# A change to a kernel

A Trainium2 kernel in raw Bass. Each change is traced through the code before it is run; then its result is given, and at the end why.

## The inputs

From the reference program:

~~~python
D_MODEL = 1024
BATCH = 1
SEQ = 256
DEPTH = 2
N_A_LAYERS = DEPTH // 2
N_B_LAYERS = DEPTH - N_A_LAYERS
CONV_WIDTH = 31
DIFF_HEADS = 8
DIFF_HEAD_DIM = 64
DIFF_V_DIM = 2 * DIFF_HEAD_DIM
ROT_DIM = DIFF_HEAD_DIM // 4
ROPE_THETA = 500000.0
Q_BLOCK = 128
MEM_TOKENS = 256
MEM_HEADS = 4
MEM_HEAD_DIM = D_MODEL // MEM_HEADS
FFN_HIDDEN = -(-(8 * D_MODEL) // (3 * 256)) * 256
RMS_EPS = 1e-6
LN_EPS = 1e-5
SUBLN_EPS = 1e-5
DEPTH_2 = 1
HEAD_DIM = 64
N_HEADS = D_MODEL // HEAD_DIM
NSA_HEADS = N_HEADS // 2
SWA_HEADS = N_HEADS - NSA_HEADS
NSA_KV = 2
NSA_GROUP = NSA_HEADS // NSA_KV
SWA_KV = 2
SWA_GROUP = SWA_HEADS // SWA_KV
MIX_WIDTH = (NSA_HEADS + SWA_HEADS) * HEAD_DIM
SWA_WINDOW = 128
NSA_WINDOW = 512
CMP_LEN = 32
CMP_STRIDE = 16
CMP_HIDDEN = 256
SLC_BLOCK = 64
SLC_TOPK = 16
NSA_BRANCHES = 3
BAND_QBLOCK = 128
SLC_QCHUNK = 64
D_FF = 2816
CONV_WIDTH_2 = 3
ROPE_THETA_2 = 10000.0
NEG = -1e30
BIG = 1e9
IN_WIDTH = int(sum(IN_SIZES))
def setup_inputs(seed=0):
    out = dict(first_inputs(seed))
    for name, value in second_inputs(seed + 1).items():
        if name != "x":
            out[name + "_2"] = value
    return out
def setup_inputs(seed=0):
    import zlib
    import numpy as np
    out = dict(_drawn_inputs(seed))
    spreads = {}
    factors = {'norm_mix': 3.047,
     'norm_mem': 8.0,
     'conv_b_pw1': 4.466,
     'conv_ln_b': 3.877,
     'kv_norm': 3.374,
     'diff_lambda_q1': 3.781,
     'diff_lambda_k1': 5.542,
     'diff_lambda_q2': 2.847,
     'diff_lambda_k2': 5.1,
     'diff_subln_g': 3.686,
     'swa_sinks_2': 4.062,
     'conv_b_2': 3.345}
    for name, (base, spread) in spreads.items():
        noise = np.random.default_rng([zlib.crc32(name.encode()), seed]).standard_normal(out[name].shape)
        drawn = base * np.exp(spread * noise) if base else spread * noise
        out[name] = __import__('jax').numpy.asarray(drawn.astype(out[name].dtype))
    for name, factor in factors.items():
        out[name] = (out[name] * factor).astype(out[name].dtype)
    return out
~~~

## The kernel

This version passes the check below. Parts that the changes do not touch are left out, as marked.

~~~python
import concourse.bass as bass
from concourse import mybir
from contextlib import ExitStack, contextmanager
import math
import numpy as np
F32 = mybir.dt.float32
F32R = mybir.dt.float32r
BF16 = mybir.dt.bfloat16
I32 = mybir.dt.int32
U32 = mybir.dt.uint32
ALU = mybir.AluOpType
ACT = mybir.ActivationFunctionType
AX_X = mybir.AxisListType.X
P = 128
D = 1024
S = 256
NT = S // P
DC = D // P
FF = 2816
FC = FF // P
KC = 8
MB = 256
# ... lines 23 to 43 left out
PLAN = [
# ... lines 45 to 52 left out
T0, G0, L0 = {}, {}, {}
# ... lines 54 to 59 left out
NTILES = {n: t for n, t, _ in PLAN}
# ... lines 61 to 82 left out
class Chain:
    def __init__(self, eng, sem):
        self.eng, self.sem, self.base, self.k, self.i, self.per = eng, sem, 0, 0, None, 0
    def link(self, ins):
        self.wait(self.mark(ins))
        return ins
# ... lines 89 to 93 left out
        at = self.base + k
        self.eng.wait_ge(self.sem, at if self.i is None else self.i * self.per + at)
    @contextmanager
    def loop(self, n, per, start=0):
        self.base += self.k
        self.k = 0
        if n - start == 1:
            yield start
            assert self.k == per, (self.k, per)
            self.base += per
        else:
            with self.eng.Fori(start, n) as i:
                self.i, self.per = i, per
                self.base -= start * per
                yield i
                assert self.k == per, (self.k, per)
                self.i = None
            self.base += n * per
        self.k = 0
@contextmanager
def loop(eng, n, start=0):
    if n - start == 1:
        yield start
    else:
        with eng.Fori(start, n) as i:
            yield i
class Steps:
    def __init__(self, sem, steps):
        self.sem, self.first, self.n = sem, {}, dict(steps)
        total = 0
        for name, n in steps:
            self.first[name] = total
            total += n
    def at(self, name, k=None):
        return self.first[name] + (self.n[name] if k is None else k)
def build(nc, weights, consts, x_in, mem_in, positions, out):
    ctx = ExitStack()
    with ctx:
        def sb(name, shape, dt=F32, where=ctx):
            return where.enter_context(nc.sbuf_tensor(name, shape, dt))
        def sem(name):
            return ctx.enter_context(nc.semaphore(name))
        raw = [sb(f"raw{j}", [P, KC, MB]) for j in range(2)]
        whi = [sb(f"whi{j}", [P, KC, MB], F32R) for j in range(2)]
        wlo = [sb(f"wlo{j}", [P, KC, MB], F32R) for j in range(2)]
# ... lines 139 to 152 stand in the diff
        cst = sb("cst", [P, NCONST + DC])
        R = sb("R", [P, S])
        TG, TU = sb("TG", [P, 2, S + 2]), sb("TU", [P, 2, S + 2])
        SG = sb("SG", [P, 2, S])
        E = sb("E", [P, 3, 2, S])
        PT = sb("PT", [P, 2, 2 * S])
        rope_c, rope_s = sb("rope_c", [P, S]), sb("rope_s", [P, S])
        ones = sb("ones", [P, P])
        rt = sb("rt", [P, 4, 16])
        nw = sb("nw", [P, 3, S])
        mx, nb, rs = (sb(n, [P, 2, 4]) for n in ("mx", "nb", "rs"))
        mx_c, rs_c = sb("mx_c", [P, 2, 8]), sb("rs_c", [P, 2, 8])
        sk, ske = sb("skm", [P, 2, 2]), sb("ske", [P, 2, 2])
        lam, gsub = sb("lamt", [P, 4]), sb("gsub", [P, 1])
        gates = sb("gates", [P, NT, 24])
        HCm = sb("HCm", [P, 2, 2, 2, 32])
        KCm, VCm = sb("KCm", [P, 16]), sb("VCm", [P, P])
# ... lines 170 to 182 stand in the diff
        products = SQ[:, 0:8, :], A[:, 18:22, :]
        SQF = MKV[:, 8:16, :]
        RF = rope_c[:, :]
        cos_r, sin_r = nw[:, 0, :], nw[:, 1, :]
        chunk_sum = nw[:, 0, :]
        EC = TG[:, :, :].rearrange("p a b -> p (a b)")[:, 0:256].rearrange("p (m u k) -> p m u k", m=2, u=8)
        PC = SG[:, :, :].rearrange("p a b -> p (a b)").rearrange("p (t m c k) -> p t m c k", t=2, m=2, c=4)
# ... lines 190 to 193 left out
        sums_of = sb("sums_of", [P, 3, NT, 4])
        total = sb("total", [P, NT])
        SUMS = {"post2": 0, "fpre2": 1, "fpost2": 2}
        acc = [ctx.enter_context(nc.psum_tensor(f"acc{j}", [P, 2, S], F32)) for j in range(2)]
        sc = ctx.enter_context(nc.psum_tensor("sc", [P, 4, 2 * S], F32))
        tp = ctx.enter_context(nc.psum_tensor("tp", [P, 2 * S], F32))
        st = ctx.enter_context(nc.psum_tensor("st", [P, 2 * S], F32))
        tap_sums = sc[:, 0, 0:S], sc[:, 1, 0:S]
        turned_of = [PT, MEM[:, 0:4, :].rearrange("p (b a) s -> p b (a s)", b=2)]
        halves = lambda bank: bank.rearrange("p (a b) -> p a b", a=2)
        late_part = {2: halves(sc[:, 2, :]), 3: halves(sc[:, 3, :])}
# ... lines 205 to 210 stand in the diff
        raw_loaded = [sem(f"raw_loaded{j}") for j in range(2)]
        cst_loaded, mem_loaded, pos_loaded = (sem(n) for n in ("cst_loaded", "mem_loaded", "pos_loaded"))
        x_loaded = [sem(f"x_loaded{p}") for p in range(4)]
        head_loaded = [sem(f"head_loaded{p}") for p in range(3)]
        hi_head, lo_head = sem("hi_head"), sem("lo_head")
        ones_ready = sem("ones_ready")
# ... lines 217 to 220 left out
        tile_done, acc_free = sem("tile_done"), sem("acc_free")
        s_given, s_taken, s_sq, s_h = sem("given"), sem("taken"), sem("sq_ready"), sem("h_ready")
# ... lines 223 to 298 left out
        def nsa_units():
            units = []
            for n, c in enumerate((4, 5, 6, 7)):
                for qt in range(NT):
                    nk = (qt + 1) * P
                    u = dict(kind="swa", scale=NSA_SCALE, keys=nk, group=n, slot=Q_SLOT + c, S=[], T=[], PV=[], qt=qt, c=c,
                             last=qt == NT - 1)
# ... lines 306 to 319 left out
            for n, c in enumerate((0, 1, 2, 3)):
                for qt in range(NT):
                    units.append(dict(kind="nsa", scale=NSA_SCALE, keys=(qt + 1) * P, group=4 + n, slot=Q_SLOT + c, qt=qt, c=c,
                                      last=qt == NT - 1))
# ... lines 324 to 341 left out
        def _(sp):
# ... lines 343 to 356 left out
            def behind_split(first, end, done=1):
                with sp.Fori(first // 2 + done, end // 2 + 1) as i:
                    for j in range(2):
                        sp.wait_ge(lo_dve, 2 * i + (j - 1 - (first - split_before(first))))
                        load(i, j)
            def behind_whole(first, end):
                with sp.Fori(first // 2 + 1, end // 2 + 1) as i:
                    for j in range(2):
                        sp.wait_ge(tile_done, 2 * i + (j - 1))
# ... lines 366 to 372 left out
            sp.wait_ge(tile_done, T0["pw1"] + 8)
# ... lines 374 to 376 left out
            for j in range(2):
                sp.wait_ge(tile_done, T0["memv"] + 4 + j + 1)
# ... lines 379 to 381 left out
            sp.wait_ge(tile_done, T0["diffq"] + 4)
# ... lines 383 to 393 left out
        def _(pool):
            pc = Chain(pool, pool_chain)
            with pc.loop(DC + 2, 4, 2) as i:
                for b in range(2):
# ... lines 398 to 403 left out
                    first, second = products[b][:, 0:1, :], products[b][:, 1:2, :]
                    if b == 0:
                        pool.tensor_tensor(out=batch_sum, in0=first, in1=second, op=ALU.add).then_inc(prod_used, 1)
                    else:
                        pc.link(pool.tensor_tensor(out=first, in0=first, in1=second, op=ALU.add))
                        pool.wait_ge(prod_used, i)
                        pool.wait_ge(conv_done, i - 1)
                        pool.tensor_tensor(out=pool_sum, in0=batch_sum, in1=first, op=ALU.add).then_inc(conv_share, 1)
                        pool.wait_ge(conv_share, i)
            pool.wait_ge(s_sq, sq.at("memo0"))
            pool.memset(E[:, :, :, :], 0.0).then_inc(turned_zero, 1)
        @block.tensor
        def _(pe):
            ident = C("ident")
            def three(dst, w, wl, x, xl, first, last):
# ... lines 419 to 424 stand in the diff
                if part == 0:
                    pe.wait_ge(mem_loaded, 2 * 16)
                    pe.wait_ge(raw_loaded[k % 2], 16 * ((T0["memk1"] + k) // 2 + 1))
                    if k:
                        pe.wait_ge(late_free, k)
                m = part // 2
                for c in range(4 * (part % 2), 4 * (part % 2) + 4):
                    mm = pe.matmul(acc[1][:, m, :], raw[k % 2][:, c, m * P:(m + 1) * P], MEM[:, c, :],
                                   start=c == 0, stop=c == KC - 1)
                if part == 3:
                    mm.then_inc(tile_done, 1)
            def whole(j, name, i, per, k, turned=False, src=None, between=None):
# ... lines 437 to 442 left out
                pe.wait_ge(acc_free, per * i + (G0[name] + k + 1))
                for m in range(2):
# ... lines 445 to 447 left out
                    for c in range(KC):
                        w, x = src[:, c, :], MEM[:, c, :]
                        mm = pe.matmul(acc[j][:, m, :], x[:, o] if turned else w[:, o], w if turned else x,
                                       start=c == 0, stop=c == KC - 1)
                mm.then_inc(tile_done, 1)
            def columns(j, xhi, xlo, m, ks=range(KC), turned=False, first=True, last=True, to=None, width=MB):
                o = slice(m * P, (m + 1) * P)
                for k in ks:
                    w, wl, x, xl = whi[j][:, k, :], wlo[j][:, k, :], xhi[:, k, :], xlo[:, k, :]
                    a, z = first and k == ks[0], last and k == ks[-1]
                    dst = (acc[j] if to is None else to)[:, m, :]
                    if turned:
                        n = slice(0, width)
                        mm = three(dst[:, n], x[:, o], xl[:, o], w[:, n], wl[:, n], a, z)
# ... lines 462 to 467 stand in the diff
                if source is not None:
                    start = 1
                    if name != "pw1":
                        tile_in(L0[name])
                    if not norm_name:
                        pe.wait_ge(acc_free, G0[name] + 1)
                    if h.n[source] == 4:
                        for p in range(4):
                            if before_pair:
                                before_pair(p)
                            pe.wait_ge(s_h, h.at(source, p + 1))
                            if name == "pw1":
                                if p < 3:
                                    pe.wait_ge(lo_head, p + 1)
                                else:
                                    tile_in(L0[name])
                            for m in range(2):
                                mm = columns(0, xhi, xlo, m, range(2 * p, 2 * p + 2), first=p == m == 0, last=p == 3 and m == 1, to=to)
                    else:
                        pe.wait_ge(s_h, h.at(source))
                        for m in range(2):
                            mm = columns(0, xhi, xlo, m, to=to)
                    mm.then_inc(tile_done, 1)
# ... lines 491 to 499 left out
                    pe.wait_ge(acc_free, G0[name] + 2)
                    columns(1, xhi, xlo, 0)
                    columns(1, xhi, xlo, 1).then_inc(tile_done, 1)
# ... lines 503 to 508 left out
                for begin, end in spans:
                  if begin == end:
                      continue
                  with loop(pe, end, begin) as i:
                    for j in range(2):
                        tile_in(2 * i + (L0[name] + j))
                        pe.wait_ge(acc_free, 2 * i + (G0[name] + j + (0 if norm_name and begin == 1 and j == 0 else 1)))
                        for m in range(2):
                            mm = columns(j, xhi, xlo, m, turned=turned)
                        mm.then_inc(tile_done, 1)
            def down(name, source, turned=False):
                def group(i, g, follow=False):
                    pe.wait_ge(acc_free, 2 * i + (G0[name] + g + 1))
                    for part in range(3):
                        j = (3 * g + part) % 2
                        ks = range(8 * part, min(8 * part + 8, FC))
                        tile_in(6 * i + (L0[name] + 3 * g + part))
                        for some in (ks[:4], ks[4:]):
                            if follow:
                                pe.wait_ge(s_h, h.at(source, some[-1] // 2 + 1))
# ... lines 529 to 542 stand in the diff
                for g in range(2):
                    group(1, g)
            def norm_stats(name, src=SQ, ready=None, chunks=DC):
                if N0[name] > 0:
                    pe.wait_ge(st_used, N0[name])
                for k in range(chunks):
                    if ready:
# ... lines 550 to 552 left out
            def to_tokens(name):
                pe.wait_ge(st_used, N0[name] + 1)
                pe.wait_ge(acc_free, G0[{"attn1": "diffk", "pre2": "win"}[name]] + 3)
# ... lines 556 to 558 left out
            def group_stats(name, g):
# ... lines 560 to 566 left out
                for tt in range(NT):
                    col = 2 * columns_of(slot) + tt
# ... lines 569 to 613 left out
            def attention(name, steps={}, between={}, between_step=None):
# ... lines 615 to 617 left out
                for s in range(len(units) + 3):
# ... lines 619 to 658 left out
                    if s >= 3 and units[s - 3]["kind"] != "cmp":
# ... lines 660 to 662 left out
                        pe.wait_ge(acc_free, g + (1 if "mem" in name else 2))
# ... lines 664 to 684 left out
            with loop(pe, 2) as i:
                for j in range(2):
                    whole(j, "memk", i, 2, j)
            def value_tile(k, between=None):
                whole(k % 2, "memv", 0, 8, k, turned=True, src=held[k % 2] if k >= 6 else None, between=between)
            def ln_mean():
                pe.wait_ge(st_used, N0["ln_mu"])
                pe.wait_ge(chunks_summed, 1)
                pe.matmul(st[:, 0:S], ones[:, :], chunk_sum, start=True, stop=True).then_inc(stat_ready, 1)
            def ln_spread():
                pe.wait_ge(ln_joined, 3)
                norm_stats("ln_var", chunks=2)
            for k in range(5):
                value_tile(k)
# ... lines 699 to 711 stand in the diff
                    break
                stage("diffk", Hhi, Hlo, source="down0", norm_name="attn1")
                stage("diffq", H2hi, H2lo)
                to_tokens("attn1")
                stage("diffv", Hhi, Hlo, turned=True)
                pe.wait_ge(acc_free, G0["attn_diff"] + 2)
                pe.wait_ge(rot_used, ROT0["win"])
                attention("attn_diff", between={0: (0, 0), 1: (0, 1), 2: (0, 2), 3: (0, 3), 5: (1, 0), 7: (1, 1), 9: (1, 2), 11: (1, 3),
                                                13: (2, 0), 15: (2, 1), 17: (2, 2), 18: (2, 3)},
                          between_step=late_keys)
                for part in range(4):
                    late_keys(3, part)
# ... lines 724 to 730 stand in the diff
            columns(0, Hhi, Hlo, 0).then_inc(tile_done, 1)
            tile_in(L0["win"] + 7)
            pe.wait_ge(acc_free, G0["win"] + 8)
            for m in range(2):
                mm = columns(1, Hhi, Hlo, m)
            mm.then_inc(tile_done, 1)
            to_tokens("pre2")
            tile_in(L0["winv"])
            pe.wait_ge(acc_free, G0["winv"] + 1)
            for m in range(2):
                mm = columns(0, Hhi, Hlo, m, turned=True, width=WIDTHS[SWA_VALUES])
            mm.then_inc(tile_done, 1)
            def hidden_part(n):
                kv, j = n // 2, (T0["cmp"] + n) % 2
                if n % 2 == 0:
                    pe.wait_ge(s_h, h.at("z", kv + 1))
                    if kv:
                        pe.wait_ge(mix_out, 1)
                    else:
                        pe.wait_ge(acc_free, G0["win"] + 8 + 2)
# ... lines 751 to 755 left out
                mm.then_inc(tile_done, 1)
            def sparse_values(m):
# ... lines 758 to 761 left out
                if m:
                    mm.then_inc(tile_done, 1)
# ... lines 764 to 794 left out
            def swa_part(n):
                if n == 0:
                    pe.wait_ge(s_h, h.at("outn", 4))
# ... lines 798 to 807 left out
            def nsa_part(t):
                if t < 2:
                    pe.wait_ge(exp_done, LAST_UNIT + 1)
                elif t == 2:
                    pe.wait_ge(acc_free, G0["wout"] + 2)
                else:
                    pe.wait_ge(pt_ready, LAST_UNIT + 1)
                if t == 0:
                    pe.wait_ge(s_h, h.at("outn"))
                heads_part(t, (0, 1, 2, 3), out_sums[t]).then_inc(tile_done, 1)
# ... lines 818 to 822 left out
            def turn_x(p):
                if p < 2:
                    pe.wait_ge(acc_free, G0["wout"] + p + 3)
# ... lines 826 to 848 left out
            pe.wait_ge(acc_free, G0["wout"] + 2 + 3)
# ... lines 850 to 853 left out
        def _(act):
            ac = Chain(act, act_chain)
            def split(load, j, done=None, between=None, width=MB):
                act.wait_ge(raw_loaded[j], load)
                if done is not None:
                    act.wait_ge(tile_done, done)
                act.activation(whi[j][:, 0:HALF, 0:width], raw[j][:, 0:HALF, 0:width], ACT.Copy).then_inc(hi_out, 1)
                if between:
                    between()
                act.activation(whi[j][:, HALF:KC, 0:width], raw[j][:, HALF:KC, 0:width], ACT.Copy).then_inc(hi_out, 1)
            def out_weight_half(t, half):
                tt = T0["wout"] + t
                k = slice(half * HALF, (half + 1) * HALF)
                if not half:
                    act.wait_ge(raw_loaded[t % 2], 16 * (tt // 2 + 1))
                    act.wait_ge(tile_done, T0["wins"] + 1)
# ... lines 870 to 875 left out
            def acc_out(name, g):
                act.wait_ge(acc_free, g + (G0[name] + 3))
# ... lines 878 to 883 left out
            def pair(t, c):
                return t[:, bass.ds(c, 2), :] if not isinstance(c, int) else t[:, c:c + 2, :]
# ... lines 886 to 891 left out
            def last_down():
                for t in range(4):
                    i, ks = t // 2, range(3 * (t % 2), 3 * (t % 2) + 3)
# ... lines 895 to 902 left out
                    act.wait_ge(tile_done, T0["down2"] + 3 * t + 3)
# ... lines 904 to 908 left out
            def residual(name, per, outs):
                for start, stop in [(0, 2)]:
                    with loop(act, stop, start) as i:
                        for g in range(2):
# ... lines 913 to 915 left out
                            ks = range(g * per // 2, (g + 1) * per // 2)
                            def parts():
# ... lines 918 to 928 left out
                                act.activation(pair(SQ, c), pair(src, c), ACT.Square).then_inc(s_sq, 1)
# ... lines 930 to 947 left out
            def as_it_is(name, k):
                at, n = ROT_SLOT[name] + 2 * k, rot_chunks(name, k)
                act.wait_ge(tile_done, T0[name] + k + 1)
                src = first_acc if k == 0 and name != "diffq" else acc[k % 2][:, :, :]
                act.activation(A[:, at:at + n, :], src[:, 0:n, :], ACT.Copy).then_inc(acc_free, 1)
            def partners(name, k):
                n, at, every, chunks = ROT0[name] + k, ROT_SLOT[name] + 2 * k, APART[name], rot_chunks(name, k)
                act.wait_ge(acc_free, G0[name] + k + 3)
# ... lines 956 to 962 left out
            def late_keys(k):
                act.wait_ge(tile_done, T0["memk1"] + k + 1)
                act.activation(pair(MKV, DC + 2 * k), acc[1][:, :, :], ACT.Copy).then_inc(late_free, 1)
            def ffn(name, func):
                conv = name == "up2"
                src = E[:, 1, :, :] if conv else TU[:, :, 2:2 + S]
                def hidden(i):
                    act.wait_ge(s_given, 2 * i + given.at(name, 2) if conv else i + given.at(name, 1))
                    act.activation(pair(FH, 2 * i), src, ACT.Copy).then_inc(s_taken, 1)
                def tap(i, j, src):
                    def first():
# ... lines 974 to 999 left out
            def attention(name, steps={}):
# ... lines 1001 to 1021 left out
                for s in range(len(units) + 5):
# ... lines 1023 to 1051 left out
                    if s >= 5 and units[s - 5]["last"]:
                        g = units[s - 5]["group"]
                        acc_out(name, g)
                        if "mem" in name:
                            act.activation(Ohi[:, 2 * g:2 * g + 2, :], A[:, 2 * g:2 * g + 2, :], ACT.Copy).then_inc(s_taken, 1)
                        else:
                            slot = units[s - 5]["slot"]
                            to = slot - (Q_SLOT if name == "attn_nsa" else 0)
                            if name == "attn_nsa":
                                act.activation(Ohi[:, to, :], A[:, slot, :], ACT.Copy, scale=C("g_out2", to, 1)).then_inc(s_taken, 1)
# ... lines 1062 to 1067 left out
            for p in range(4):
                act.wait_ge(x_loaded[p], 16)
                hi_scaled(pair(Hhi, 2 * p), pair(X, 2 * p), gcol("g_mix0"), 2 * p).then_inc(s_taken, 1)
# ... lines 1071 to 1074 left out
                act.activation(pair(whi[0], 2 * p), pair(raw[0], 2 * p), ACT.Copy).then_inc(hi_out if p % 2 else hi_head, 1)
            for p in range(4):
                act.activation(pair(SQ, 2 * p), pair(X, 2 * p), ACT.Square).then_inc(s_sq, 1)
# ... lines 1078 to 1119 left out
            act.wait_ge(acc_free, G0["memk"] + 2)
            def key_tile(k):
                act.wait_ge(tile_done, T0["memk"] + k + 1)
                act.activation(pair(MKV, 2 * k), acc[k % 2][:, :, :], ACT.Copy).then_inc(acc_free, 1)
            def value_tile(k):
                act.wait_ge(tile_done, T0["memv"] + k + 1)
                act.activation(pair(MKV, 2 * DC + 2 * k), acc[k % 2][:, :, :], ACT.Copy).then_inc(acc_free, 1)
# ... lines 1127 to 1145 left out
            pw2 = 16 * (T0["pw2"] // 2 + 1)
            for p in range(4):
                act.wait_ge(s_given, given.at("ln_sq", p + 1))
                act.activation(pair(SQ, 2 * p), pair(UC, 2 * p), ACT.Square).then_inc(s_sq, 1)
# ... lines 1150 to 1153 left out
            for p in range(4):
                act.wait_ge(s_given, given.at("ln", p + 1))
                for c in range(2 * p, 2 * p + 2):
                    ac.link(act.activation(SQ[:, c, :], UC[:, c, :], ACT.Silu, scale=C("ln_g", c, 1), bias=C("ln_b", c, 1)))
                act.activation(Ohi[:, 2 * p:2 * p + 2, :], SQ[:, 2 * p:2 * p + 2, :], ACT.Copy).then_inc(s_taken, 1)
# ... lines 1159 to 1167 left out
            for layer in range(2):
# ... lines 1169 to 1183 left out
                for p in range(4):
                    act.wait_ge(s_given, given.at("sub", p + 1))
# ... lines 1186 to 1226 left out
            for p in range(5):
                if p < 4:
                    act.wait_ge(h_turned, p + 1)
                    hi_scaled(pair(Hhi, 2 * p), halves(sc[:, p, :]), gcol("g_fpre2"), 2 * p).then_inc(s_taken, 1)
# ... lines 1231 to 1236 left out
        def _(dve):
            ch = Chain(dve, dve_chain)
# ... lines 1239 to 1262 left out
            def tile(name, i, per, k):
                dve.wait_ge(tile_done, per * i + (T0[name] + k + 1))
            def col(name, c):
                return cst[:, bass.ds(c + C0[name][0], 1)] if not isinstance(c, int) else C(name, c, 1)
            def pair(t, c):
                return t[:, bass.ds(c, 2), :] if not isinstance(c, int) else t[:, c:c + 2, :]
            def both(ap):
                return ap.unsqueeze(1).broadcast_to((P, 2, S))
            def out_acc(ins):
                ins.then_inc(acc_free, 1)
# ... lines 1273 to 1324 left out
            def last_down():
                dve.wait_ge(rows_loaded, 2 * 16)
                for t in range(4):
                    i, ks = t // 2, range(3 * (t % 2), 3 * (t % 2) + 3)
                    for kk in ks[:-1]:
                        ahead("down2", i, 6, kk, last=i == 1 and kk >= 4)
                    tile("down2", i, 6, ks[-1])
                    if t == 3:
# ... lines 1333 to 1337 left out
                        continue
                    dve.tensor_tensor(out=M2[:, t::4, :], in0=acc[t % 2][:, :, :], in1=gain_row("g_fpost2", t), op=ALU.mult)                        .then_inc(rows_scaled, 1)
                    if t != 1:
                        ahead("down2", i, 6, ks[-1])
                    dve.wait_ge(s_sq, sq.at("down2", t + 1))
                    dve.sem_inc(acc_free, 1)
                    if t == 1:
                        ahead("down2", i, 6, ks[-1])
            def residual(name, per, outs):
                for start, stop in [(0, 2)]:
                    with loop(dve, stop, start) as i:
                        for g in range(2):
                            def weights(ks):
                                for kk in ks:
                                    ahead(name, i, per, kk)
                            ks = range(g * per // 2, (g + 1) * per // 2)
                            weights(ks[:-1])
# ... lines 1355 to 1367 stand in the diff
                                if outs:
                                    dve.wait_ge(acc_free, 2 * i + (G0[name] + g + 3))
                                    dve.wait_ge(s_taken, 2 * i + taken.at(name, g + 1))
                                for hi, lo, gain in outs:
                                    ins = lo_scaled(pair(lo, c), pair(X, c), pair(hi, c), gain, c)
                                if outs:
                                    ins.then_inc(s_h, 1)
                                if g and name in JOINED_BEHIND:
                                    dve.wait_ge(s_sq, 2 * i + sq.at(name, 2))
                                    for q in (SQ, SQF) if name == "down1" else (SQ,):
                                        dve.tensor_tensor(out=pair(q, 4 * i), in0=pair(q, 4 * i), in1=pair(q, 4 * i + 2), op=ALU.add)\
                                            .then_inc(pairs_joined, 1)
                            if g:
                                ahead(name, i, per, ks[-1], between=parts)
# ... lines 1382 to 1432 left out
            def hidden_rest(name, i, src):
                dve.wait_ge(s_taken, 2 * i + taken.at(name, 2))
                dve.tensor_tensor(out=pair(FL, 2 * i), in0=src, in1=f(pair(FH, 2 * i)), op=ALU.subtract).then_inc(s_h, 1)
            def ffn(name, norm_name):
                up = TU[:, :, 2:2 + S]
                for start, stop in first_turn(11, norm_name):
                    with loop(dve, stop, start) as i:
                        evacuate(name, i, 0, times_r(TG[:, :, 2:2 + S], 0, not start), norm_name)
                        if start:
                            dve.wait_ge(s_given, i + given.at(name, 0))
                            hidden_rest(name, i + (-1), up)
                            dve.wait_ge(s_h, i + h.at(name, 0))
                        evacuate(name, i, 1, times_r(up, 1), norm_name)
                        dve.wait_ge(acc_free, 2 * i + (G0[name] + 4))
# ... lines 1447 to 1450 left out
            def short_conv(dst, src, c):
                before = [None, None]
                for tap in (1, 2):
                    for k in range(2):
                        w = col("cw2", 3 * (c + k) + tap)
                        if tap == 2:
                            ch.wait(before[k])
# ... lines 1458 to 1462 left out
            def conv_ffn(name, norm_name):
                up = E[:, 1, :, :]
                for start, stop in first_turn(11, norm_name):
                    with ch.loop(stop, 3 + 4 + (0 if start else SUM_LINKS), start) as i:
# ... lines 1467 to 1486 left out
                        if start:
                            dve.wait_ge(s_given, 2 * i + given.at(name, 0))
                            hidden_rest(name, i + (-1), up)
                            dve.wait_ge(s_h, i + h.at(name, 0))
# ... lines 1491 to 1523 left out
            def attention(name, steps={}):
# ... lines 1525 to 1534 left out
                def out_rest(s):
                    if name == "attn_nsa" and 6 <= s and units[s - 6]["last"]:
# ... lines 1537 to 1539 left out
                        dve.scalar_tensor_tensor(out=Olo[:, to, :], in0=A[:, slot, :], scalar=C("g_out2", to, 1),
                                                 in1=f(Ohi[:, to, :]), op0=ALU.mult, op1=ALU.subtract).then_inc(s_h, 1)
                for s in range(len(units) + 6):
# ... lines 1543 to 1604 left out
                    if "mem" in name and s >= 6:
                        g = units[s - 6]["group"]
                        dve.wait_ge(s_taken, taken.at(name, g + 1))
                        dve.tensor_tensor(out=Olo[:, 2 * g:2 * g + 2, :], in0=A[:, 2 * g:2 * g + 2, :],
                                          in1=f(Ohi[:, 2 * g:2 * g + 2, :]), op=ALU.subtract).then_inc(s_h, 1)
# ... lines 1610 to 1617 left out
            dve.sem_inc(acc_free, 2)
            for p in range(4):
                dve.wait_ge(s_taken, taken.at("x0", p + 1))
                lo_scaled(pair(Hlo, 2 * p), pair(X, 2 * p), pair(Hhi, 2 * p), "g_mix0", 2 * p).then_inc(s_h, 1)
# ... lines 1622 to 1639 left out
            def conv_taps(c, first, end):
                for tap in range(first, end):
# ... lines 1642 to 1647 left out
                    else:
                        ch.wait(before[k])
# ... lines 1650 to 1652 left out
            def conv_end(c):
                ch.wait(before[0])
# ... lines 1655 to 1663 left out
            def gated(i):
                dve.wait_ge(acc_free, G0["pw1"] + 2 * i + 4)
# ... lines 1666 to 1718 left out
            for p in range(1, 4):
                dve.wait_ge(s_sq, sq.at("ln", p + 1))
# ... lines 1721 to 1725 left out
            for p in range(4):
                dve.tensor_tensor(out=pair(UC, 2 * p), in0=pair(UC, 2 * p), in1=both(R[:, :]), op=ALU.mult).then_inc(s_given, 1)
            def ln_rest(p):
                dve.wait_ge(s_taken, taken.at("ln", p + 1))
                dve.tensor_tensor(out=Olo[:, 2 * p:2 * p + 2, :], in0=SQ[:, 2 * p:2 * p + 2, :],
                                  in1=f(Ohi[:, 2 * p:2 * p + 2, :]), op=ALU.subtract).then_inc(s_h, 1)
# ... lines 1732 to 1747 left out
            dve.wait_ge(acc_free, G0["pw2"] + 2)
# ... lines 1749 to 1764 left out
            for layer in range(2):
                project(f"memq{layer}", A, f"mem{layer}")
                dve.wait_ge(acc_free, G0[f"attn_mem{layer}"] + 2)
# ... lines 1768 to 1783 left out
                dve.wait_ge(acc_free, G0["diffv"] + 2)
# ... lines 1785 to 1788 left out
                dve.wait_ge(spread_ready, IN_COLUMNS.index("sub") + 1)
                dve.wait_ge(acc_free, G0["attn_diff"] + 8 + 2)
                for p in range(4):
                    q = A[:, 2 * p:2 * p + 2, :]
                    dve.tensor_tensor(out=q, in0=sc[:, p, :].rearrange("p (a b) -> p a b", a=2), in1=q, op=ALU.mult).then_inc(s_given, 1)
                for p in range(4):
                    dve.wait_ge(s_taken, taken.at("sub", p + 1))
                    q = slice(2 * p, 2 * p + 2)
                    dve.scalar_tensor_tensor(out=Olo[:, q, :], in0=A[:, q, :], scalar=gsub[:, 0:1], in1=f(Ohi[:, q, :]),
                                             op0=ALU.mult, op1=ALU.subtract).then_inc(s_h, 1)
# ... lines 1799 to 1811 left out
            def window_blocks(kv):
                if kv:
                    dve.wait_ge(s_h, h.at("z", kv))
                    dve.wait_ge(acc_free, G0["win"] + 8 + 2)
# ... lines 1816 to 1827 left out
            def window_rest(kv):
                dve.wait_ge(s_given, given.at("z", kv + 1))
                dve.wait_ge(s_taken, taken.at(f"z{kv}"))
                dve.tensor_tensor(out=FHf[:, (2 * kv + 1) * 480:(2 * kv + 2) * 480], in0=ZT,
                                  in1=f(FHf[:, 2 * kv * 480:(2 * kv + 1) * 480]), op=ALU.subtract).then_inc(s_h, 1)
# ... lines 1833 to 1841 left out
            dve.wait_ge(acc_free, G0["win"] + 7 + 2)
# ... lines 1843 to 1854 left out
            def hidden_out(kv):
                tile("cmp", 0, 4, 2 * kv + 1)
                dve.tensor_copy(TG[0:ROWS, kv, 2:2 + S], acc[1][0:ROWS, 0, :]).then_inc(mix_out, 1)
                ahead("cmp", 0, 4, kv + 1)
            def step7():
                tile("wins", 0, 1, 0)
                values_out(0, acc[1]).then_inc(mix_out, 1)
# ... lines 1862 to 1889 left out
            first, second, quotient, second2 = (factors[:, 2 * k:2 * k + 2] for k in range(4))
# ... lines 1891 to 1901 left out
            for t in range(4):
                tile("wout", 0, 4, t)
                dve.wait_ge(part_taken, 2 * t + 2 if t < 2 else t + 3)
                for tt in range(NT):
                    part = M2[:, 4 * tt + t, :]
                    ins = dve.scalar_tensor_tensor(out=part, in0=out_sums[t][:, tt, :], scalar=quotient[:, tt:tt + 1],
                                                   in1=part, op0=ALU.mult, op1=ALU.add)
                ins.then_inc(acc_free, 1)
                dve.wait_ge(acc_free, G0["wout"] + t + 3)
# ... lines 1911 to 1925 left out
            def lows(p):
                dve.wait_ge(s_taken, taken.at("post", p + 1))
                lo_scaled(pair(Hlo, 2 * p), halves(sc[:, p, :]), pair(Hhi, 2 * p), "g_fpre2", 2 * p).then_inc(s_h, 1)
# ... lines 1929 to 1951 left out
def column_tile(w, cols, k0=0):
    part = w[k0:k0 + KC * P][:, cols]
# ... lines 1954 to 1956 left out
def weight_tiles(w):
# ... lines 1958 to 1975 left out
    for layer in range(2):
# ... lines 1977 to 1989 left out
    at = np.cumsum([0, 512, 128, 128, 128, 128, 128, 128, 24, 512, 128, 128])
    q_n, k_c, v_c, k_s, v_s, k_w, v_w, g_n, q_w, k_sw, v_sw = (int(a) for a in at[:-1])
    pairs = [hd for c in range(4) for hd in (c, 4 + c)]
    turned = lambda a, n=P: in_heads(TURNED2, a, n)
# ... lines 1994 to 2078 left out
~~~

## The check

Each version is built for the chip and then run in the instruction-level simulator with its race detector on. The run must end, and the outputs must be finite and agree with the reference within bounds. A version can fail by a data race, a semaphore race, a deadlock, NaN or inf, wrong values, a read of memory that it has not written, or a refusal by the build. The simulator fills memory that was never written with NaN and refuses most reads of bytes that still belong to an earlier tile.

## Change 1, to the kernel above

~~~diff
--- before.py
+++ after.py
@@ -139,14 +139,14 @@
         X = sb("X", [P, DC, S])
         SQ = sb("SQ", [P, DC, S])
         with ExitStack() as shared:
-            Hhi, Hlo = sb("Hhi", [P, DC, S], F32R, shared), sb("Hlo", [P, DC, S], F32R, shared)
+            H1 = sb("H1", [P, 2, DC, S], F32R, shared)
+        Hhi, Hlo = H1[:, 0, :, :], H1[:, 1, :, :]
         held = [sb(f"held{j}", [P, KC, MB]) for j in range(2)]
         with ExitStack() as shared:
             H2 = sb("H2", [P, 2, DC, S], F32R, shared)
         H2hi, H2lo = H2[:, 0, :, :], H2[:, 1, :, :]
         MEM = sb("MEM", [P, DC, S])
         EW = sb("EW", [P, 2, 2, 2 * S])
-        FH = sb("FH", [P, FC, S], F32R)
         with ExitStack() as shared:
             KVr = sb("KVr", [P, 4 * DC, S], F32R, shared)
         MKV = sb("MKV", [P, 4 * DC, S])
@@ -170,13 +170,16 @@
         ident_b, causal_b, band_b = (sb(n, [P, P], BF16) for n in ("ident_b", "causal_b", "band_b"))
         cmask_b = sb("cmask_b", [P, 32], BF16)
         with ExitStack() as shared:
-            FL = sb("FL", [P, FC, S], F32R, shared)
+            FHL = sb("FHL", [P, 2, FC, S], F32R, shared)
+        FH, FL = FHL[:, 0, :, :], FHL[:, 1, :, :]
+        sb("FH_room", [P, FC, S])
         A = sb("A", [P, FC, S])
         Af = A[:, :, :].rearrange("p c s -> p (c s)")
         U = Af[:, 0:DC * (S + CONV - 1)].rearrange("p (c s) -> p c s", c=DC)
         UC = A[:, 10:18, :]
         FHf = FH[:, :, :].rearrange("p c s -> p (c s)")
-        Ohi, Olo = FH[:, 0:8, :], FH[:, 8:16, :]
+        O2 = FHL[:, 0, 0:16, :].rearrange("p (l c) s -> p l c s", l=2)
+        Ohi, Olo = O2[:, 0, :, :], O2[:, 1, :, :]
         V2 = Af[:, 16 * S:20 * S].rearrange("p (t n) -> p t n", t=NT)
         ZT = Af[:, 20 * S:20 * S + 480]
         batch_sum, pool_sum = E[:, 0, 0:1, :], E[:, 1, 0:1, :]
@@ -205,6 +208,7 @@
         out_sums = [halves(sc[:, 0, :]), halves(sc[:, 1, :]), acc[0][:, :, :], acc[1][:, :, :]]
         out_weights = [(whi[0], wlo[0]), (whi[1], wlo[1]), (Hhi, Hlo),
                        (KVr[:, 8:16, :], KVr[:, 24:32, :])]
+        wide = [sc[:, 2 * j:2 * j + 2, :] for j in range(2)]
         first_acc = tp[:, :].rearrange("p (a b) -> p a b", a=2)
         second_tp = acc[1][:, :, :].rearrange("p a b -> p (a b)")
         last_rows = [acc[1][:, 0, :], sc[:, 0, 0:S]]
@@ -419,6 +423,9 @@
                 pe.matmul(dst, w, x, start=first, stop=False)
                 pe.matmul(dst, w, xl, start=False, stop=False)
                 return pe.matmul(dst, wl, x, start=False, stop=last)
+            def both_parts(dst, w, wl, x, first, last):
+                pe.matmul(dst.rearrange("p (l s) -> p l s", l=2), w, x, start=first, stop=False)
+                return pe.matmul(dst[:, 0:S], wl, x[:, 0, :], start=False, stop=last)
             def tile_in(t):
                 pe.wait_ge(lo_dve, t + 1)
             def late_keys(k, part):
@@ -462,6 +469,25 @@
                     else:
                         mm = three(dst, w[:, o], wl[:, o], x, xl, a, z)
                 return mm
+            def wide_columns(j, x2, m, ks=range(KC)):
+                o = slice(m * P, (m + 1) * P)
+                for k in ks:
+                    mm = both_parts(wide[j][:, m, :], whi[j][:, k, o], wlo[j][:, k, o], x2[:, :, k, :], k == 0, k == KC - 1)
+                return mm
+            def wide_stage(name, x2, source):
+                tile_in(L0[name])
+                pe.wait_ge(acc_free, G0[name] + 1)
+                for p in range(4):
+                    pe.wait_ge(s_h, h.at(source, p + 1))
+                    for m in range(2):
+                        mm = wide_columns(0, x2, m, range(2 * p, 2 * p + 2))
+                mm.then_inc(tile_done, 1)
+                for t in range(1, NTILES[name]):
+                    tile_in(L0[name] + t)
+                    pe.wait_ge(acc_free, G0[name] + t + 1)
+                    for m in range(2):
+                        mm = wide_columns(t % 2, x2, m)
+                    mm.then_inc(tile_done, 1)
             def stage(name, xhi, xlo, turned=False, source=None, norm_name=None, before_pair=None):
                 start = 0
                 to = first_acc if norm_name else None
@@ -529,14 +555,14 @@
                             for m in range(2):
                                 for k in some:
                                     o = slice(m * P, (m + 1) * P)
-                                    if turned:
+                                    if not turned:
+                                        mm = both_parts(wide[g][:, m, :], whi[j][:, k - 8 * part, o], wlo[j][:, k - 8 * part, o],
+                                                        FHL[:, :, k, :], k == 0, k == FC - 1)
+                                    else:
                                         dst = last_rows[m] if i == g == 1 else acc[g][:, m, :]
                                         mm = three(dst, FH[:, k, o], FL[:, k, o], whi[j][:, k - 8 * part, :],
                                                    wlo[j][:, k - 8 * part, :],
                                                    k == 0 and (m == 0 or i == g == 1), k == FC - 1 and (m == 1 or i == g == 1))
-                                        continue
-                                    mm = three(acc[g][:, m, :], whi[j][:, k - 8 * part, o], wlo[j][:, k - 8 * part, o],
-                                               FH[:, k, :], FL[:, k, :], m == k == 0, m == 1 and k == FC - 1)
                         mm.then_inc(tile_done, 1)
                 group(0, 0, follow=True)
                 group(0, 1)
@@ -699,13 +725,13 @@
             value_tile(5, between=ln_mean)
             value_tile(6, between=ln_spread)
             value_tile(7)
-            stage("pw2", Ohi, Olo, source="ln")
+            wide_stage("pw2", O2, "ln")
             pe.wait_ge(consts_ready, 1)
             for layer, before in ((0, "pw2"), (1, "diffo")):
                 stage(f"memq{layer}", Hhi, Hlo, source=before, norm_name=f"mem{layer}")
                 pe.wait_ge(acc_free, G0[f"attn_mem{layer}"] + 2)
                 attention(f"attn_mem{layer}")
-                stage(f"memo{layer}", Ohi, Olo, source=f"attn_mem{layer}")
+                wide_stage(f"memo{layer}", O2, f"attn_mem{layer}")
                 stage(f"gu{layer}", Hhi, Hlo, source=f"memo{layer}", norm_name=f"ffn{layer}")
                 down(f"down{layer}", f"gu{layer}")
                 if layer == 1:
@@ -724,7 +750,7 @@
                 pe.wait_ge(late_free, 4)
                 spread("sub", [(2 * hd + tt, sc[:, hd // 2, (hd % 2) * S + tt * P:][:, 0:P])
                                for hd in range(DIFF_HEADS) for tt in range(NT)])
-                stage("diffo", Ohi, Olo, source="sub")
+                wide_stage("diffo", O2, "sub")
             stage("win", Hhi, Hlo, source="down1", norm_name="pre2")
             tile_in(L0["win"] + 6)
             pe.wait_ge(acc_free, G0["win"] + 7)
@@ -1355,13 +1381,14 @@
                             tile(name, i, per, ks[-1])
                             c = 4 * i + 2 * g
                             if name == "pw2":
-                                dve.scalar_tensor_tensor(out=pair(X, c)[:, 0, :], in0=acc[g][:, 0, :], scalar=col("b_pw2", c),
+                                dve.scalar_tensor_tensor(out=pair(X, c)[:, 0, :], in0=wide[g][:, 0, 0:S], scalar=col("b_pw2", c),
                                                          in1=pair(X, c)[:, 0, :], op0=ALU.add, op1=ALU.add)
-                                dve.scalar_tensor_tensor(out=pair(X, c)[:, 1, :], in0=acc[g][:, 1, :], scalar=col("b_pw2", c + 1),
-                                                         in1=pair(X, c)[:, 1, :], op0=ALU.add, op1=ALU.add).then_inc(acc_free, 1)
+                                dve.scalar_tensor_tensor(out=pair(X, c)[:, 1, :], in0=wide[g][:, 1, 0:S], scalar=col("b_pw2", c + 1),
+                                                         in1=pair(X, c)[:, 1, :], op0=ALU.add, op1=ALU.add)
                             else:
-                                dve.tensor_tensor(out=pair(X, c), in0=acc[g][:, :, :], in1=pair(X, c), op=ALU.add)\
-                                    .then_inc(acc_free, 1)
+                                dve.tensor_tensor(out=pair(X, c), in0=wide[g][:, :, 0:S], in1=pair(X, c), op=ALU.add)
+                            dve.tensor_tensor(out=pair(X, c), in0=wide[g][:, :, S:2 * S], in1=pair(X, c), op=ALU.add)\
+                                .then_inc(acc_free, 1)
                             if not g:
                                 weights(ks[-1:])
                             def parts():
~~~

### Trace

1. The diff, hunk by hunk.
- Allocation, top: `Hhi`/`Hlo` become views of `H1` [P,2,DC,S]. `FH` loses its own allocation.
- Allocation, lower: `FHL` [P,2,FC,S] is taken and released, then `FH_room` and `A` are allocated. `FH`, `FL` are views of `FHL`, and `Ohi`, `Olo` are views of `O2`.
- `wide[j]` = `sc[:, 2j:2j+2, :]`, so PSUM banks 0-1 and 2-3 of `sc`.
- `both_parts`: one matmul of 512 columns, then one of 256 columns.
- `wide_columns`, `wide_stage`: new tensor-engine stage with waits on `lo_dve`, `acc_free`, `s_h` and increments of `tile_done`.
- `down`, not turned: `acc[g]` becomes `wide[g]`.
- `pw2`, `memo0`, `memo1`, `diffo` move to `wide_stage`.
- Vector `residual`: reads `wide[g]` halves with two passes over `X`. `acc_free` is incremented on the last instruction.

2. Does the allocation still lay out correctly? `Hhi` and `Hlo` were 8*256*4 = 8192 B each in sequence, and `H1` is 16384 B. `held0` and `held1`, 8192 B each, follow the release as before. `FHL` takes 2*22*256*4 = 45056 B. After release, `FH_room` takes 22528 and `A` 22528. `FL` therefore overlays `A`, as the old released `FL` did, and `FH` overlays a room nobody addresses. The total is unchanged, and the overlay of `A` on `FL` is the old one.

3. Are the `O2` views the old bytes? `FHL[:, 0, 0:16, :]` split as l=2, c=8 gives chunks 0..7 and 8..15 of `FH`, the same as the old `Ohi` and `Olo`. The writers `Ohi[:, 2 * p:2 * p + 2, :]` and `Olo[...]` keep their names and land there.

4. Is the new matmul legal? `wide[j][:, m, :]` is 512 fp32 = 2048 B, one bank, and the moving operand `x2[:, :, k, :]` is [128, 2, 256], 512 columns. The Trainium skill's PSUM page allows up to 512 output columns within one bank. Both operands are F32R, and the 512 columns fit exactly.

5. Is the accumulation right? For m=0, k=0: `start=True` clears bank 2j and writes w*xhi in columns 0..255 and w*xlo in 256..511. Then `wl*xhi` adds to columns 0..255. At k=7 the second matmul has `stop=True`. For m=1 the bank is 2j+1, so its own start clears nothing of m=0. In `wide_stage`, p=0 runs ks (0,1) for both m and p=3 runs (6,7), so k==0 occurs once per bank. Half 0 plus half 1 equals the three old products. In `down`, g=0 uses banks 0,1 and g=1 banks 2,3; part 0 has k=0 and part 2 ends at k=21, the same structure. The arithmetic is intact.

6. Are the banks of `sc` free when a stage begins? For `diffo`, the vector loop reads `sc[:, p, :]` for p=0..3 with `s_given`, and only afterwards does the second loop increment `s_h`. The tensor engine waits `s_h` at `sub` 1 before touching banks 0 and 1. The p=3 read is issued before that increment, on a strict FIFO queue, and the second loop also waits on `s_taken`. For `memo`, the source `s_h` increments at `s >= 6`, after the group's scores; the p=0 wait is only for the first group. Could later units still be using `sc`? The tensor queue issues `wide_stage` after all its score and value matmuls, but the exponent reads of later score banks are on the scalar engine. The last value matmuls depend on those exponents, and the tensor engine already waited for them to issue these. That closes through the chain, though the exact waits lie in omitted lines.

7. Do the counts of `acc_free` hold? Old: one increment per tile. New: one per tile, on the final `tensor_tensor`. `wide_stage` waits `G0 + t + 1`: t=0 needs G0+1, t=1 G0+2, t=2 G0+3. With the initial `dve.sem_inc(acc_free, 2)`, t=2 waits until tile 0 was evacuated, before rewriting `wide[0]`. `tile_done` rises once per tile, four times. No stall follows.

8. Now the vector pair in `residual`. For `pw2`, i=0, g=0, c=0:
`dve.scalar_tensor_tensor(out=pair(X, c)[:, 0, :], in0=wide[g][:, 0, 0:S], ...)` writes X chunk 0; the second writes chunk 1, with its former `.then_inc(acc_free, 1)` gone. Directly after comes `dve.tensor_tensor(out=pair(X, c), in0=wide[g][:, :, S:2 * S], in1=pair(X, c), op=ALU.add)`, which reads chunks 0 and 1. Is there a wait between? No `dve.wait_ge` and no `ch.link`/`ch.wait` stands there, and neither earlier instruction increments anything.

9. Does queue order cover it? The Trainium skill's VectorE page warns that the drain does not make a same-engine read-after-write safe: measured, the tail of a just-written tile is read stale unless a semaphore or an intervening vector instruction separates them. The chunk-1 writer here is immediately followed by its reader. The `else` branch has the same shape: a `tensor_tensor` writes `pair(X, c)` and the next one reads all of it.

10. Is that consistent with how the kernel treats such pairs elsewhere? After the addition, `dve.wait_ge(acc_free, 2 * i + (G0[name] + g + 3))` precedes `lo_scaled(... pair(X, c) ...)`, which makes the engine wait for its own write. `short_conv` has `ch.wait(before[k])` before its second tap, and the pool uses `pc.link` before reading `first`. The later `acc_free` wait comes after both additions and cannot order one before the other. The suspicion stands.

11. Remaining places: `PSUM` collisions between `wide[0]` read by vector and `wide[1]` written by tensor concern different banks. Scalar's `residual` source lines are omitted, so whether it reads another place cannot be settled.

12. Weighing: layout, operand shapes, flags and counts all close. The unordered write and read of `X` is certain in every tile of `pw2`, the first wide residual, and in each later one. Nothing printed would fail earlier. The forecast is that the race detector reports the two vector instructions on `X`.

Verdict before the run: it fails with a data race (chance of passing: 5 in 100).

### Result

The version failed with a data race.

~~~text
RaceCondition: Single-core race (core 0)
READ(X) without proper synchronization with prior op WRITE(X) which is DVE instruction #280, but this READ is only synchronized with DVE instructions through #278.
Prior Instruction I-8772 : DVE TensorScalarPtr out=[dt.float32@X_set:R[DVE_tmp_8770][[2048, 128], [1, 256]]] in=[dt.float32@sc_set:[[2048, 128], [1, 256]], dt.float32@cst_set:R[DVE_tmp_8777][[2068, 128], [1, 1]], dt.float32@X_set:R[DVE_tmp_8770][[2048, 128], [1, 256]]] op0=AluOpType.add reverse0=False op1=AluOpType.add reverse1=False apply_transpose=False is_tensor_scalar_addr=False is_scalar_tensor_tensor=True is_tensor_tensor_scan=False negate_second_output=False 
Current Instruction I-8792 : DVE TensorTensor out=[dt.float32@X_set:R[DVE_tmp_8770][[2048, 128], [1, 512]]] in=[dt.float32@sc_set+256:[[2048, 128], [512, 2], [1, 256]], dt.float32@X_set:R[DVE_tmp_8770][[2048, 128], [1, 512]]] op=AluOpType.add  update:S[acc_free]++1
~~~

## Trying a fix

Steps 8 and 9 found it: I-8772, DVE instruction #280, is the `pw2` bias addition into `X`; I-8792 is the added `tensor_tensor` whose read of `X` is synchronized only through #278. The `else` branch named in step 9 needs the same link.

~~~diff
--- before.py
+++ after.py
@@ -1372,5 +1372,5 @@
             def residual(name, per, outs):
                 for start, stop in [(0, 2)]:
-                    with loop(dve, stop, start) as i:
+                    with ch.loop(stop, 2, start) as i:
                         for g in range(2):
                             def weights(ks):
@@ -1384,8 +1384,8 @@
                                 dve.scalar_tensor_tensor(out=pair(X, c)[:, 0, :], in0=wide[g][:, 0, 0:S], scalar=col("b_pw2", c),
                                                          in1=pair(X, c)[:, 0, :], op0=ALU.add, op1=ALU.add)
-                                dve.scalar_tensor_tensor(out=pair(X, c)[:, 1, :], in0=wide[g][:, 1, 0:S], scalar=col("b_pw2", c + 1),
-                                                         in1=pair(X, c)[:, 1, :], op0=ALU.add, op1=ALU.add)
+                                ch.link(dve.scalar_tensor_tensor(out=pair(X, c)[:, 1, :], in0=wide[g][:, 1, 0:S], scalar=col("b_pw2", c + 1),
+                                                                 in1=pair(X, c)[:, 1, :], op0=ALU.add, op1=ALU.add))
                             else:
-                                dve.tensor_tensor(out=pair(X, c), in0=wide[g][:, :, 0:S], in1=pair(X, c), op=ALU.add)
+                                ch.link(dve.tensor_tensor(out=pair(X, c), in0=wide[g][:, :, 0:S], in1=pair(X, c), op=ALU.add))
                             dve.tensor_tensor(out=pair(X, c), in0=wide[g][:, :, S:2 * S], in1=pair(X, c), op=ALU.add)\
                                 .then_inc(acc_free, 1)
~~~

Each tile links the last write of its first pass, so the second pass waits for it; the chunk 0 write precedes that link in the same queue. Each turn has one link for each `g`, hence `ch.loop(stop, 2, start)`, while `acc_free` keeps its counts. The remaining risks are a chain link in a left-out helper, which would break the assertion on two, and a bank conflict in `sc` that the first race hid. Passing is likely. Chance of passing: 80 in 100.

The patched version passed the check.

The pass bears out the missing wait and, in the same run, the link in both branches and the count of two per trip; neither branch was tested alone, and the patched version was not run on a chip. The patch cures the fault with one wait per tile, which the dependence needs. It gives up no part of the change. The body of `Chain.mark` and the head of `Chain.wait` are in the left-out lines 89 to 93, so that `ch.link` increments the chain's semaphore and waits for that count is inferred from their use.

## Why change 1 failed

A read-after-write between two vector instructions needs a completion wait or an explicit drain: the message shows that the check asks for synchronization, and the Trainium skill's VectorE page states that AWS's compiler treats a same-engine read-after-write as needing a semaphore. Before the change one pass finished `X`, and its `acc_free` increment, awaited before `lo_scaled`, covered that reader. The page says one intervening op removed staleness in its tests, which would cover chunk 0. Its stale reads took the written tail at once; here the reader reaches chunk 1 after 256 elements. Harm on a chip is unclear.

The trace in hindsight. Steps 8 and 9 decided it. The message names the chunk-0 writer, which step 8 quotes, while step 9 dwells on the chunk-1 writer next to the reader; both lack the same wait. Step 6 rests partly on left-out attention lines, as it says itself, and step 11 leaves the scalar engine's `residual` open. The patched version keeps `wide`, `O2`, `both_parts` and the shared storage, so the layout, bank, flag and `acc_free` doubts of steps 2 to 7 are settled for the simulator only.

To carry over. When a vector instruction reads what an earlier one in the same queue wrote, as when one update of a buffer is split into two, check that a completion wait or an explicit drain stands between the write and the read, because a wait on the last instruction's increment orders only what comes after that wait.
